# A change to a kernel

A Trainium2 kernel in Tile for eight cores. Each change is traced through the code before it is run; then its result is given, and at the end why.

## The inputs

From the reference program:

~~~python
D_MODEL = 2048
BATCH = 1
SEQ = 256
DEPTH = 1
ATT_HEAD_DIM = 64
ATT_Q_HEADS = 16
ATT_KV_HEADS = 4
ATT_GROUP = ATT_Q_HEADS // ATT_KV_HEADS
WINDOW = 128
ATT_BLOCK = WINDOW
ATT_WIDTH = ATT_Q_HEADS * ATT_HEAD_DIM
KV_WIDTH = ATT_KV_HEADS * ATT_HEAD_DIM
POOL_WINDOWS = (2, 4, 8, 16)
POOL_GROUPS = len(POOL_WINDOWS)
POOL_WIDTH = D_MODEL // 2
POOL_GROUP_DIM = POOL_WIDTH // POOL_GROUPS
D_INNER = D_MODEL
SSM_HEAD_DIM = 64
SSM_HEADS = D_INNER // SSM_HEAD_DIM
SSM_GROUPS = 4
HEADS_PER_GROUP = SSM_HEADS // SSM_GROUPS
D_STATE = 128
CONV_K = 4
CHUNK = 128
CONV_CH = D_INNER + 2 * SSM_GROUPS * D_STATE
N_BRANCH = 3
D_FF = -(-8 * D_MODEL // (3 * 256)) * 256
EPS = 1e-6
IN_WIDTHS = (ATT_WIDTH, KV_WIDTH, KV_WIDTH, POOL_WIDTH, D_INNER, CONV_CH, SSM_HEADS, N_BRANCH * D_MODEL)
IN_COLS = sum(IN_WIDTHS)
kernel_name = 'hybrid_gated_swa_pool_ssd_block'
_drawn_inputs = setup_float32
def setup_float32(seed: int = 0) -> dict:
    key = jax.random.key(0)
    ks = jax.random.split(key, 24)
    f32 = jnp.float32
    def nrm(k, shape, scale):
        return jax.random.normal(k, shape, f32) * scale
    dt0 = jnp.exp(jax.random.uniform(ks[6], (DEPTH, SSM_HEADS), f32, np.log(1e-3), np.log(1e-1)))
    dt_bias = dt0 + jnp.log(-jnp.expm1(-dt0))
    a_log = jnp.log(jax.random.uniform(ks[7], (DEPTH, SSM_HEADS), f32, 1.0, 16.0))
    return {
        'x': nrm(ks[0], (BATCH, SEQ, D_MODEL), 1.0),
        'ln1_w': 1.0 + nrm(ks[1], (DEPTH, D_MODEL), 0.05),
        'w_in': nrm(ks[2], (DEPTH, D_MODEL, IN_COLS), D_MODEL ** -0.5),
        'attn_sink': nrm(ks[3], (DEPTH, ATT_Q_HEADS), 0.5),
        'conv_w': nrm(ks[4], (DEPTH, CONV_K, CONV_CH), CONV_K ** -0.5),
        'conv_b': nrm(ks[5], (DEPTH, CONV_CH), 0.02),
        'dt_bias': dt_bias,
        'a_log': a_log,
        'd_skip': 1.0 + nrm(ks[8], (DEPTH, SSM_HEADS), 0.1),
        'ssm_norm_w': 1.0 + nrm(ks[9], (DEPTH, D_INNER), 0.05),
        'pool_w': nrm(ks[10], (DEPTH, POOL_GROUPS, POOL_GROUP_DIM, POOL_GROUP_DIM), POOL_GROUP_DIM ** -0.5),
        'pool_scale': 1.0 + nrm(ks[11], (DEPTH, POOL_WIDTH), 0.1),
        'w_attn_br': nrm(ks[12], (DEPTH, ATT_WIDTH, D_MODEL), ATT_WIDTH ** -0.5),
        'w_pool_br': nrm(ks[13], (DEPTH, POOL_WIDTH, D_MODEL), POOL_WIDTH ** -0.5),
        'w_ssm_br': nrm(ks[14], (DEPTH, D_INNER, D_MODEL), D_INNER ** -0.5),
        'w_out': nrm(ks[15], (DEPTH, D_MODEL, D_MODEL), D_MODEL ** -0.5),
        'ln2_w': 1.0 + nrm(ks[16], (DEPTH, D_MODEL), 0.05),
        'w_gate_up': nrm(ks[17], (DEPTH, D_MODEL, 2 * D_FF), D_MODEL ** -0.5),
        'w_down': nrm(ks[18], (DEPTH, D_FF, D_MODEL), D_FF ** -0.5),
        'final_w': 1.0 + nrm(ks[19], (D_MODEL,), 0.05),
    }
def setup_float32(seed=0):
    import zlib
    import numpy as np
    out = dict(_drawn_inputs(seed))
    spreads = {}
    factors = {'attn_sink': 8.0, 'conv_b': 4.188}
    for name, (base, spread) in spreads.items():
        noise = np.random.default_rng([zlib.crc32(name.encode()), seed]).standard_normal(out[name].shape)
        drawn = base * np.exp(spread * noise) if base else spread * noise
        out[name] = __import__('jax').numpy.asarray(drawn.astype(out[name].dtype))
    for name, factor in factors.items():
        out[name] = (out[name] * factor).astype(out[name].dtype)
    return out
def setup_inputs():
    return {k: jnp.asarray(v).astype(jnp.bfloat16) for k, v in setup_float32(0).items()}
~~~

## The kernel

This version passes the check below. Parts that the changes do not touch are left out, as marked.

~~~python
import numpy as np
import ml_dtypes
from concourse import mybir
import concourse.bass as bass
from concourse.replica_groups import PhysicalAddress, get_dma_mask_from_physical, logical_to_physical_core_id
ALL = ("core_a", "core_b", "hbm")
P = 128
BF = mybir.dt.bfloat16
F32 = mybir.dt.float32
ACTF = mybir.ActivationFunctionType
OP = mybir.AluOpType
EPS = 1e-6
NEG = -1e30
def input_shard_spec():
    return {
        "w_attn_br": (None, None, ALL),
        "w_pool_br": (None, None, ALL),
        "w_ssm_br": (None, None, ALL),
        "w_out": (None, None, ALL),
        "w_down": (None, None, ALL),
        "ln2_w": (None, ALL),
        "ssm_norm_w": (None, ALL),
# ... lines 23 to 44 left out
def kernel(tc, ins, outs):
    nc = tc.nc
    T = nc.tensor
    V = nc.vector
    A = nc.scalar
    G = nc.gpsimd
    S = nc.sync
# ... lines 52 to 55 left out
    pid = nc.sync.partition_id()
# ... lines 57 to 65 left out
    ):
        def ps(shape=(P, 512), dt=F32, tag="ps"):
            return pp.tile(list(shape), dt, name=tag, tag=tag, bufs=5 if tag == "ps" else 3)
        def wtile(name, cols, tag=None, k=16):
            return wp.tile([P, k, cols], BF, name=name, tag=tag or name)
        cst = cp.tile([P, 8 * P], BF, name="cst")
# ... lines 72 to 75 left out
        amask = cst[:, 512:896]
        ones = cst[:, 896:1024]
        A.dma_start(out=cst[:, 0:256], in_=ctab[:, :])
        vr1 = cp.tile([16, P], BF, name="vr1")
        G.dma_start(out=vr1[:], in_=ins["ln1_w"][0].rearrange("(k p) -> k p", p=P))
        sqd = cp.tile([P, 2], F32, name="sqd")
        V.memset(sqd[:, 0:1], 1.0)
        V.memset(ones, 1.0)
        epsc = cp.tile([P, 1], F32, name="epsc")
        V.memset(epsc[:], EPS)
        eps4 = cp.tile([P, 1], F32, name="eps4")
        V.memset(eps4[:], 4 * EPS)
        A.preload_act_table_set("natural_log_exp_and_others")
        zw = cp.tile([P, 256], BF, name="zw", tag="fw")
        V.memset(zw[:], 0.0)
        pairv = pidv // 2
        zs = cp.tile([P, 2], BF, name="zs")
        V.tensor_copy(zs[:], zw[:, ds(pairv * 2, 2)])
        pwm = ps((P, 256), tag="pj")
        def warm(n):
            for i in range(n):
                T.matmul(pwm[:], ones, zw[:], start=True, stop=True)
        warm(11)
        x_sb = kp.tile([P, 2, 2048], BF, name="x_sb", tag="big", bufs=1)
        xr_ = ins["x"][0].rearrange("(b p) d -> p b d", p=P)
        win = ins["w_in"][0].rearrange("(k p) c -> p k c", p=P)
        pair = pid // 2
        par = pid % 2
        def load(dst, src, pieces):
            k = src.shape[1]
            n = {4: 5, 2: 3 if k == 8 else 2}.get(pieces, pieces)
            cuts = [i * k // n for i in range(n + 1)]
            for a, b in zip(cuts, cuts[1:]):
                S.dma_start(out=dst[:, a:b, :], in_=src[:, a:b, :])
        def load_x(c):
            S.dma_start(out=x_sb[:, :, c * 512:(c + 1) * 512], in_=xr_[:, :, c * 512:(c + 1) * 512])
        w_xs = wtile("w_xs", 256, "s0")
        def load_xs(c):
            S.dma_start(out=w_xs[:, 4 * c:4 * c + 4, :], in_=win[:, 4 * c:4 * c + 4, ds(pid * 256 + 4608, 256)])
        load_x(0)
        load_x(1)
        load_xs(0)
        load_x(2)
        load_xs(1)
        load_x(3)
        load_xs(2)
        load_xs(3)
        zg = wtile("zg", 1024, "L")
        w_z = zg[:, :, 0:256]
        w_bc = wtile("w_bc", 128)
        w_dt = wtile("w_dt", 32, k=2)
        S.dma_start(out=w_dt[:], in_=ins["w_in"][0][ds(pid * 256, 256), 7680:7712].rearrange("(k p) c -> p k c", p=P))
        load(w_bc, win[:, :, ds(par * 512 + pair * 128 + 6656, 128)], 4)
        load(w_z, win[:, :, ds(pid * 256 + 2560, 256)], 4)
        w_f2 = wtile("w_f2", 320, "f2")
        load(w_f2[:, :, 0:64], win[:, :, ds(pair * 64 - par * 256 + 1280, 64)], 2)
        load(w_f2[:, :, 64:320], win[:, :, ds(pair * 256 - par * 1536 + 1536, 256)], 4)
        w_g = [zg[:, :, 256 * (i + 1):256 * (i + 2)] for i in range(3)]
        def load_g(br):
            load(w_g[br], win[:, :, ds(pid * 256 + (7712 + br * 2048), 256)], 4)
        load_g(0)
        load_g(1)
        hj = cp.tile([P, 8], BF, name="hj")
        wgu_ = ins["w_gate_up"][0].rearrange("(k p) c -> p k c", p=P)
        nhalf = cp.tile([P, 8], F32, name="nhalf")
        G.memset(nhalf[:], -0.5)
        vra = cp.tile([15, P], BF, name="vra")
        vrb = cp.tile([5, P], BF, name="vrb")
# ... lines 144 to 149 left out
        G.dma_start(out=vra[12:14, :], in_=cb_[0, ds(pidg * 256, 256)].rearrange("(j p) -> j p", p=P))
        G.dma_start(out=vra[8:12, :], in_=cw[:, ds(bcg_off, 128)])
        G.dma_start(out=vra[14:15, :], in_=cb_[:, ds(bcg_off, 128)])
        smalls = cp.tile([P, 14], BF, name="smalls")
        G.dma_start(out=smalls[:, 0:4], in_=ins["dt_bias"][0].partition_broadcast(P))
        G.dma_start(out=smalls[:, 4:8], in_=ins["a_log"][0].partition_broadcast(P))
        G.dma_start(out=smalls[:, 8:12], in_=ins["d_skip"][0].partition_broadcast(P))
        G.dma_start(out=smalls[:, 12:14], in_=ins["attn_sink"][0].partition_broadcast(P))
        G.dma_start(out=vrb[0:2, :], in_=ins["ssm_norm_w"][0].rearrange("(j p) -> j p", p=P))
        G.dma_start(out=vrb[2:4, :], in_=ins["ln2_w"][0].rearrange("(j p) -> j p", p=P))
        G.dma_start(out=vrb[4:5, :], in_=ins["pool_scale"][:, ds(pidg * 128, 128)])
        band = cp.tile([P, 384], BF, name="band")
        G.dma_start(out=band[:], in_=btab[ds(pidg, 1), :, :].rearrange("o p c -> (o p) c"))
        xr = kp.tile([P, 3, 260], BF, name="xr")
        G.memset(xr[:, :, 0:3], 0.0)
        def gbuf(name, shape, dt=BF):
            return cp.tile(shape, dt, name=name, tag=name)
        hT = cp.tile([P, 16, 256], BF, name="hT", tag="hT")
        BC = gbuf("BC", [P, 2, 256])
        ap_g = gbuf("ap_g", [P, 2, 8, 256])
        attg = ap_g[:, 0]
        pqx = gbuf("pqx", [P, 2, 512])
        dtg = gbuf("dtg", [P, 8, 8], F32)
        kvx = gbuf("kvx", [P, 2, 128])
        ymg = ap_g[:, 1]
        ssmg = gbuf("ssmg", [P, 8, 512])
        mrgg = gbuf("mrgg", [P, 2, 8, 2, 128])
        h2g = gbuf("h2g", [P, 2, 8, 2, 128])
        ssqg = gbuf("ssqg", [P, 8, 2], F32)
        sq2g = gbuf("sq2g", [P, 8, 2], F32)
        sq3g = gbuf("sq3g", [P, 2, 8], F32)
        shared = [BC[:], attg, pqx[:], kvx[:], dtg[:], ymg, ssmg[:], ssqg[:], *[g[:, th].rearrange("p r j t -> p r (j t)") for g in (mrgg, h2g) for th in range(2)], sq2g[:]]
        AGP = "R p f -> S p R f"
        with tc.collective(replica_groups=[list(range(8))], shared_outs=shared, sems=len(shared)) as cc:
            free_sems = list(cc.sems)
            def gather(dst, src):
                s = free_sems.pop(0)
                inc = cc.remote_dma_broadcast_einops(dst, src, remote_sem=s, repeat=AGP)
                cc.wait_inc(s, inc, acquire=[dst])
            def pair_exchange(dst, src):
                s = free_sems.pop(0)
                n = 0
                for arm in tc.SwitchCoreId([mybir.EngineType.Pool], n=128):
                    rank = arm.logical % 8
                    me = int(arm) % 128
                    n = 0
                    for r in (rank ^ 1, rank):
                        to = logical_to_physical_core_id(arm.logical - rank + r, arm.node_id_4)
                        pa = PhysicalAddress.from_phys(to, node_id=arm.node_id_4)
                        mask = get_dma_mask_from_physical(me, to)
                        n += mask.bit_count()
                        cc.remote_dma(dst[:, rank % 2], src, remote_sem=s, pid=pa.pnc, routing_id=pa.rid, dma_engine_mask=mask)
                cc.wait_inc(s, n, acquire=[dst])
            ss1 = kp.tile([P, 2, 4], F32, name="ss1")
            ln1c = cp.tile([P, 16], F32, name="ln1c")
            pxs = ps((P, 2, 256), tag="pj")
            def pair_mm(p, wt, k0, k1):
                for k in range(k0, k1):
                    for j in range(2):
                        T.matmul(p[:, j, :], wt[:, k, j * 128:(j + 1) * 128], hT[:, k, :], start=(k == 0 and j == 0), stop=(k == 15 and j == 1))
            def stats(c):
                cs = slice(c * 512, (c + 1) * 512)
                junka = kp.tile([P, 512], BF, name="junka", tag="j1")
                A.activation(junka[:], x_sb[:, 0, cs], ACTF.Square, accum_out=ss1[:, 0, c:c + 1])
                junkv = kp.tile([P, 512], BF, name="junkv", tag="j2")
                V.scalar_tensor_tensor(junkv[:], x_sb[:, 1, cs], 1.0, x_sb[:, 1, cs], OP.mult, OP.mult,
                                       accum_out=ss1[:, 1, c:c + 1])
            pts = {}
            def transp(c):
                pts[c] = [ps((P, 2, 256), BF) for _ in range(2)]
                for kk in range(4):
                    for b in range(2):
                        k = c * 4 + kk
                        T.transpose(pts[c][kk // 2][:, kk % 2, b * 128:(b + 1) * 128], x_sb[:, b, k * 128:(k + 1) * 128], ident)
            def evac(c):
                V.tensor_tensor(hT[:, c * 4:c * 4 + 2, :], pts[c][0][:], ln1c[:, c * 4:c * 4 + 2].unsqueeze(2).to_broadcast([P, 2, 256]), OP.mult)
                for kk in range(2, 4):
                    k = c * 4 + kk
                    A.activation(hT[:, k, :], pts[c][1][:, kk - 2, :], ACTF.Copy, scale=ln1c[:, k:k + 1])
            pv = ps((P, 64), BF, tag="pj")
            T.transpose(pv[:, 0:16], vr1[:], ident[0:16, 0:16])
# ... lines 231 to 243 left out
            hTo = kp.tile([P, 2, 256], BF, name="hTo")
# ... lines 245 to 252 left out
            dts = kp.tile([P, 8, 2, 4], F32, name="dts")
            A.copy(dts[:].rearrange("p r b h -> p b r h"), pdt[:].rearrange("p b (r h) -> p b r h", h=4))
            s_dt = free_sems.pop(0)
            inc = cc.remote_dma_broadcast_einops(dtg[:], dts[:].rearrange("p r b h -> p r (b h)"), remote_sem=s_dt, rearrange="R P S F -> S P R F")
            cc.wait_inc(s_dt, inc, acquire=[dtg[:]])
            pair_mm(pxs, w_xs, 12, 16)
            def diag_rows(name, r, n):
                hi = kp.tile([P, n, 128], BF, name=name + "h", tag="dgh")
                lo = kp.tile([P, n, 128], BF, name=name + "l", tag="dgl")
                for b in range(n):
                    V.tensor_scalar(hi[:, b, :], ident, r[:, b:b + 1], None, OP.mult)
                    V.scalar_tensor_tensor(lo[:, b, :], ident, r[:, b:b + 1], hi[:, b, :], OP.mult, OP.subtract)
                return hi, lo
            def bcast_rows(hi, lo):
                p = ps((P, 256))
                T.matmul(p[:], ones, hi[:], start=True, stop=False)
                T.matmul(p[:], ones, lo[:], start=False, stop=True)
                return p
            ms = kp.tile([P, 2], F32, name="ms")
            V.tensor_reduce(ms[:], ss1[:], mybir.AxisListType.X, OP.add)
            sd = kp.tile([P, 2], F32, name="sd")
            A.activation(sd[:], ms[:], ACTF.Ln, bias=epsc[:], scale=1.0 / 2048)
            rstd1 = kp.tile([P, 2], F32, name="rstd1")
# ... lines 276 to 279 left out
            pbc = ps((P, 256), tag="pj")
            def bc_mm(k0, k1):
                for k in range(k0, k1):
                    T.matmul(pbc[:], w_bc[:, k, :], hT[:, k, :], start=(k == 0), stop=(k == 15))
            bc_mm(0, 12)
            prb = bcast_rows(dh, dl)
            r1B = kp.tile([P, 256], F32, name="r1B")
            A.copy(r1B[:], prb[:])
            aexp = cp.tile([P, 4], F32, name="aexp")
# ... lines 289 to 291 left out
            pz = ps((P, 2, 256), tag="pj")
            pair_mm(pz, w_z, 0, 16)
            pwd = cp.tile([P, 1], F32, name="pwd")
# ... lines 295 to 300 left out
            vca = cp.tile([P, 16], F32, name="vca")
            V.tensor_copy(vca[:, 0:15], pva[:, 0:15])
            hv = cp.tile([P, 16], F32, name="hv")
            V.tensor_scalar(hv[:, 0:15], vca[:, 0:15], 0.5, None, OP.mult)
            def r1x(n):
                return r1B[:].unsqueeze(1).to_broadcast([P, n, 256])
            V.tensor_tensor(xr[:, 0:2, 3:259], pxs[:], r1x(2), OP.mult)
            V.tensor_tensor(xr[:, 2, 3:259], pbc[:], r1B[:], OP.mult)
            xcT = kp.tile([P, 3, 256], BF, name="xcT")
            accs, ths = {}, {}
            def conv_acc(i):
                acc = accs[i] = kp.tile([P, 256], F32, name="acc", tag=f"acc{i}")
                V.tensor_scalar(acc[:], xr[:, i, 0:256], hv[:, 4 * i:4 * i + 1], hv[:, 12 + i:13 + i], OP.mult, OP.add)
                for kk in range(1, 4):
                    V.scalar_tensor_tensor(acc[:], xr[:, i, kk:kk + 256], hv[:, 4 * i + kk:4 * i + kk + 1], acc[:], OP.mult, OP.add)
                th = ths[i] = kp.tile([P, 256], BF, name="thc", bufs=3)
                A.activation(th[:], acc[:], ACTF.Tanh)
            def conv_fin(i):
                V.scalar_tensor_tensor(xcT[:, i, :], ths[i][:], 1.0, accs[i][:], OP.add, OP.mult)
            pvb = ps((P, 64), BF)
            T.transpose(pvb[:, 0:5], vrb[:], ident[0:5, 0:5])
            kvm = kp.tile([P, 2, 64], BF, name="kvm")
            u_sb = kp.tile([P, 2, 256], BF, name="u_sb")
            pf = [ps((P, 320), tag="pj") for _ in range(2)]
# ... lines 325 to 332 left out
            dsum = kp.tile([P, 8], F32, name="dsum")
            V.tensor_reduce(dsum[:], dtg[:].rearrange("p r f -> p f r"), mybir.AxisListType.X, OP.add)
            dtr = kp.tile([P, 2, 4], F32, name="dtr")
            for b in range(2):
                V.scalar_tensor_tensor(dtr[:, b, :], dsum[:, 4 * b:4 * b + 4], rstd1[:, b:b + 1], smalls[:, 0:4], OP.mult, OP.add)
            ab = kp.tile([P, 8], F32, name="ab")
# ... lines 339 to 341 left out
            ex = kp.tile([P, 8], F32, name="ex")
            A.activation(ex[:], ab[:], ACTF.Exp, scale=-1.0)
            lg = kp.tile([P, 8], F32, name="lg")
# ... lines 345 to 348 left out
            zp = kp.tile([P, 2, 256], F32, name="zp")
            V.tensor_tensor(zp[:], pz[:], r1x(2), OP.mult)
            thz = kp.tile([P, 2, 256], BF, name="thz")
            A.activation(thz[:], zp[:], ACTF.Tanh, scale=0.5)
            dt_ = kp.tile([P, 2, 4], F32, name="dt_")
            V.scalar_tensor_tensor(dt_[:].rearrange("p b h -> p (b h)"), dtf, 0.0, lg[:], OP.max, OP.add)
            dta = kp.tile([P, 2, 4], BF, name="dta")
            for b in range(2):
                V.scalar_tensor_tensor(dta[:, b, :], dt_[:, b, :], -1.0, aexp[:], OP.mult, OP.mult)
            R = []
            for b, E in ((0, V), (1, G)):
                r = kp.tile([P, 4, 128], BF, name=f"R{b}", tag=f"R{b}")
# ... lines 361 to 370 left out
            zz = kp.tile([P, 2, 256], F32, name="zz", tag="f2z")
            V.scalar_tensor_tensor(zz[:], thz[:], 1.0, zp[:], OP.add, OP.mult)
            vcb = cp.tile([P, 12], F32, name="vcb")
            V.tensor_copy(vcb[:, 0:5], pvb[:, 0:5])
            dcol = cp.tile([P, 2], F32, name="dcol")
            V.tensor_copy(dcol[0:64, :], smalls[0:64, 8:12:2])
            V.tensor_copy(dcol[64:128, :], smalls[64:128, 9:12:2])
            nsk = cp.tile([P, 2, 2], F32, name="nsk")
            V.tensor_scalar(nsk[:], smalls[:, 12:14].unsqueeze(2).to_broadcast([P, 2, 2]), -1.0, None, OP.mult)
            gate = cp.tile([P, 3, 2, 256], BF, name="gate")
            pgt = {}
            def gate_mm(br, k0, k1):
                if k0 == 0:
                    pgt[br] = ps((P, 2, 256), tag="pj")
                pair_mm(pgt[br], w_g[br], k0, k1)
            def gate_fin(br):
                gp = kp.tile([P, 2, 256], F32, name="gp2", tag="zp")
                V.tensor_tensor(gp[:], pgt[br][:], r1x(2), OP.mult)
                A.activation(gate[:, br], gp[:], ACTF.Tanh, scale=0.5)
# ... lines 390 to 399 left out
            pqs = kp.tile([P, 512], BF, name="pqs")
            A.copy(pqs[:], pm[:])
            pair_exchange(pqx[:], pqs[:])
            pw = cp.tile([P, 2, 128], BF, name="pw")
# ... lines 404 to 407 left out
            qT = kp.tile([P, 256], BF, name="qT")
# ... lines 409 to 414 left out
            cbs = kp.tile([P, 2, 128], BF, name="cbs")
            V.tensor_tensor(cbs[:], pcb[:], tri.unsqueeze(1).to_broadcast([P, 2, 128]), OP.mult)
            b_nat = kp.tile([P, 128], BF, name="b_nat")
            A.copy(b_nat[:], pb[:])
            xdt = kp.tile([P, 2, 4, 64], BF, name="xdt")
# ... lines 420 to 424 left out
            dte = kp.tile([P, 4], F32, name="dte")
            A.activation(dte[:], pde[:], ACTF.Exp)
            D = []
            for b in range(2):
                pse = ps((P, 4, 128))
                T.matmul(pse[:], lst, R[b][:], start=True, stop=True)
                dec = kp.tile([P, 4, 128], BF, name=f"dec{b}")
# ... lines 432 to 435 left out
            eac = kp.tile([P, 4, 128], BF, name="eac")
            A.activation(eac[:], pac[:], ACTF.Exp)
            xw = kp.tile([P, 4, 64], BF, name="xw")
            V.tensor_tensor(xw[:], xdt[:, 0], dte[:].unsqueeze(2).to_broadcast([P, 4, 64]), OP.mult)
            M = []
            for b in range(2):
                m = kp.tile([P, 4, 128], BF, name=f"M{b}", tag=f"R{b}")
                V.tensor_tensor(m[:], D[b][:], cbs[:, b, :].unsqueeze(1).to_broadcast([P, 4, 128]), OP.mult)
                M.append(m)
            cts = kp.tile([P, 4, 128], BF, name="cts")
# ... lines 446 to 449 left out
            prev = kp.tile([P, 256], BF, name="prev")
# ... lines 451 to 465 left out
            kT = kp.tile([P, 256], BF, name="kT")
            A.copy(kT[:], pkt[:])
            ys = kp.tile([P, 2, 256], F32, name="ys", tag="f1y")
            gT = kp.tile([P, 2, 256], BF, name="gT")
            gn = kp.tile([P, 2, 256], BF, name="gn")
# ... lines 471 to 479 left out
            w_s0 = wtile("w_s0", 256, k=8)
            load(w_s0, wsv[:, 0:8, :], 2)
            V.tensor_tensor(gT[:], ys[:], zz[:], OP.mult)
            sqt = kp.tile([P, 2, 256], BF, name="sqt")
# ... lines 484 to 493 left out
            mx = kp.tile([P, 2, 2], F32, name="mx")
            sk = kp.tile([P, 2, 2], F32, name="sk")
            den = kp.tile([P, 2, 2], F32, name="den")
            nmx = kp.tile([P, 2, 2], F32, name="nmx")
            pr = kp.tile([P, 2, 384], BF, name="pr")
# ... lines 499 to 507 left out
            ym = kp.tile([P, 256], BF, name="ym")
# ... lines 509 to 515 left out
            ssq = kp.tile([P, 2], F32, name="ssq")
            V.tensor_copy(ssq[:], psq[:])
            gather(ssqg[:], ssq[:])
            w_s1 = wtile("w_s1", 256, k=8)
# ... lines 520 to 525 left out
            esk = kp.tile([P, 2, 2], F32, name="esk")
# ... lines 527 to 529 left out
            rin = kp.tile([P, 2, 2], F32, name="rin")
            V.reciprocal(rin[:], den[:])
            pr2 = kp.tile([P, 2, 384], BF, name="pr2")
            for h in range(2):
                V.tensor_scalar(pr2[:, h, 0:128], pr[:, h, 0:128], rin[:, h, 0:1], None, OP.mult)
                V.tensor_scalar(pr2[:, h, 128:384], pr[:, h, 128:384], rin[:, h, 1:2], None, OP.mult)
            gate_fin(1)
            gate_mm(2, 0, 6)
            ppt = ps((P, 6, 128), BF)
# ... lines 539 to 541 left out
            pT = kp.tile([P, 6, 128], BF, name="pT")
            V.tensor_copy(pT[:], ppt[:])
            gs = kp.tile([P, 4, 2], F32, name="gs")
            V.tensor_tensor(gs[:], ssqg[:, 0::2, :], ssqg[:, 1::2, :], OP.add)
            gs2 = kp.tile([P, 8], F32, name="gs2")
            V.tensor_scalar(gs2[:], gs[:].rearrange("p g b -> p (g b)"), 1.0 / 512, 4 * EPS, OP.mult, OP.add)
            grs = kp.tile([P, 8], F32, name="grs")
            G.tensor_tensor(grs[:], gs2[:], nhalf[:], OP.pow)
            rB = kp.tile([P, 4, 256], BF, name="rB")
            dgs = []
            for g2 in range(2):
                dg = kp.tile([P, 4, 128], BF, name="dg", bufs=2)
                V.tensor_tensor(dg[:], ident.unsqueeze(1).to_broadcast([P, 4, 128]), grs[:, 4 * g2:4 * g2 + 4].unsqueeze(2).to_broadcast([P, 4, 128]), OP.mult)
                dgs.append(dg)
            gate_mm(2, 6, 11)
            pat = ps((P, 256))
            for h in range(2):
                o = slice(h * 64, h * 64 + 64)
                T.matmul(pat[o, 0:128], kvx[:, 0, 0:64], pT[:, 3 * h, :], start=True, stop=True)
                T.matmul(pat[o, 128:256], kvx[:, 0, 0:64], pT[:, 3 * h + 1, :], start=True, stop=False)
                T.matmul(pat[o, 128:256], kvx[:, 0, 64:128], pT[:, 3 * h + 2, :], start=False, stop=True)
            gate_mm(2, 11, 16)
            attT = kp.tile([P, 256], BF, name="attT")
            A.copy(attT[:], pat[:])
            gather(attg, attT[:])
            w_o = wtile("w_o", 256, "s0")
            A.copy(w_o[:, 0, 0:1], attT[:, 0:1])
            load(w_o, ins["w_out"][0].rearrange("(k p) c -> p k c", p=P), 4)
            g01t = wtile("g01t", 256, "f2")
            g01, g01b = g01t[:, 0:8], g01t[:, 8:16]
            load(g01t, wgu_[:, :, ds(pid * 704, 256)], 4)
            xsl = cp.tile([P, 2, 256], BF, name="xsl")
            G.tensor_copy(xsl[:], x_sb[:, :, ds(pidg * 256, 256)])
            id2 = cp.tile([P, P], BF, name="id2")
            G.tensor_scalar(id2[:], ident, 2.0, None, OP.mult)
            for g2 in range(2):
                prb = ps((P, 4, 128))
                T.matmul(prb[:], ones, dgs[g2][:], start=True, stop=True)
                A.copy(rB[:, 2 * g2:2 * g2 + 2, :], prb[:].rearrange("p (g b) t -> p g (b t)", b=2))
            gate_fin(2)
            mA = kp.tile([P, 2, 256], F32, name="mA", tag="f1y")
            mB = kp.tile([P, 2, 256], F32, name="mB", tag="f2z")
            def branch(w, rhs, ts):
                n = ts.stop - ts.start
                p = ps((P, 2, n))
                for j in range(2):
                    for r in range(8):
                        T.matmul(p[:, j, :], w[:, r, j * 128:(j + 1) * 128], rhs[:, r, ts], start=(r == 0), stop=(r == 7))
                return p
            p = branch(w_pb, ymg, slice(0, 256))
            po = [ps((P, 2, 128), tag="pj") for _ in range(2)]
            ssn = kp.tile([P, 16, 256], BF, name="ssn", tag="big", bufs=1)
            ssv = ssmg[:].rearrange("p r (j t) -> p (r j) t", j=2)
            def ssn_mul(E, th, groups):
                for g in groups:
                    o = ssn[:, 4 * g:4 * g + 4, th * 128:th * 128 + 128]
                    E.tensor_tensor(o, ssv[:, 4 * g:4 * g + 4, th * 128:th * 128 + 128],
                                    rB[:, g, th * 128:th * 128 + 128].unsqueeze(1).to_broadcast([P, 4, 128]), OP.mult)
            ssn_mul(V, 0, range(4))
            ssn_mul(V, 1, range(4))
            V.scalar_tensor_tensor(mA[:], gate[:, 1], 1.0, p[:], OP.add, OP.mult)
            mT = kp.tile([P, 2, 2, 128], BF, name="mT")
            for th in range(2):
                ts = slice(th * 128, th * 128 + 128)
                p = branch(w_ab, attg, ts)
                V.scalar_tensor_tensor(mB[:, :, ts], gate[:, 0, :, ts], 1.0, p[:], OP.add, OP.mult)
                V.tensor_tensor(mA[:, :, ts], mA[:, :, ts], mB[:, :, ts], OP.add)
                p = ps((P, 2, 128))
                for r in range(16):
                    for j in range(2):
                        T.matmul(p[:, j, :], (w_s0 if r < 8 else w_s1)[:, r % 8, j * 128:(j + 1) * 128], ssn[:, r, ts], start=(r == 0 and j == 0), stop=(r == 15 and j == 1))
                V.scalar_tensor_tensor(mB[:, :, ts], gate[:, 2, :, ts], 1.0, p[:], OP.add, OP.mult)
                V.tensor_tensor(mT[:, th], mA[:, :, ts], mB[:, :, ts], OP.add)
                gather(mrgg[:, th].rearrange("p r j t -> p r (j t)"), mT[:, th].rearrange("p j t -> p (j t)"))
                if th == 0:
                    u01a = wtile("u01a", 256, "u01", 8)
                    V.tensor_copy(u01a[:, 0, 0:1], mT[:, 0, 0, 0:1])
                    load(u01a, wgu_[:, 0:8, ds(pid * 704 + 5632, 256)], 2)
            h2 = kp.tile([P, 2, 2, 128], BF, name="h2")
            x2 = kp.tile([P, 2, 2, 128], BF, name="x2")
            sq2 = kp.tile([P, 2, 2, 128], BF, name="sq2")
            ln2b = vcb[:, 2:4].unsqueeze(2).to_broadcast([P, 2, 128])
            for th in range(2):
                for j in range(2):
                    T.matmul(po[th][:, j, :], xsl[:, th, j * 128:(j + 1) * 128], id2[:], start=(j == 0), stop=False)
                for j in range(2):
                    for k in range(16):
                        T.matmul(po[th][:, j, :], w_o[:, k, j * 128:(j + 1) * 128], mrgg[:, th, k // 2, k % 2, :], start=False, stop=(j == 1 and k == 15))
                V.tensor_tensor(h2[:, th], po[th][:], ln2b, OP.mult)
                gather(h2g[:, th].rearrange("p r j t -> p r (j t)"), h2[:, th].rearrange("p j t -> p (j t)"))
                if th == 0:
                    u01b = wtile("u01b", 256, "u01b", 8)
                    V.tensor_copy(u01b[:, 0, 0:1], h2[:, 0, 0, 0:1])
                    load(u01b, wgu_[:, 8:16, ds(pid * 704 + 5632, 256)], 2)
                if th == 1:
                    gru = wtile("gru", 1024, "L")
                    V.tensor_copy(gru[:, 0, 0:1], h2[:, 1, 0, 0:1])
                    load(gru[:, :, 0:448], wgu_[:, :, ds(pid * 704 + 256, 448)], 8)
                    load(gru[:, :, 512:960], wgu_[:, :, ds(pid * 704 + 5632 + 256, 448)], 8)
                A.activation(sq2[:, th], po[th][:], ACTF.Square)
                A.activation(x2[:, th], po[th][:], ACTF.Copy, scale=0.5)
            psq2 = ps((P, 2))
            for b in range(2):
                for j in range(2):
                    T.matmul(psq2[:, b:b + 1], sq2[:, b, j, :], ones[:, 0:1], start=(j == 0), stop=(j == 1))
            ssq2 = kp.tile([P, 2], F32, name="ssq2")
            V.tensor_copy(ssq2[:], psq2[:])
            gather(sq2g[:], ssq2[:])
            gr = gru[:, :, 0:512]
            ur = gru[:, :, 512:1024]
            wd = ins["w_down"][0].rearrange("(r q) c -> q r c", r=8)
            dn01 = wtile("dn01", 256, "s0")
            dn = [dn01[:, 0:8], dn01[:, 8:16], None, None, None]
            load(dn[0], wd[0:128, :, :], 2)
            load(dn[1], wd[128:256, :, :], 2)
            def load_dn(f, tag, gate_ap):
                V.tensor_tensor(hj[:, 2 + f:3 + f], gate_ap, dn_old[tag][:, 0, 0:1], OP.mult)
                dn[f] = wtile(f"dn{f}", 256, tag, k=8)
                load(dn[f], wd[f * 128:(f + 1) * 128, :, :], 2)
            dn_old = {"w_s0": w_s0, "w_s1": w_s1, "w_pb": w_pb}
            x3t = kp.tile([P, 2, 8, 256], BF, name="x3t", tag="big", bufs=1)
            G.memset(x3t[:], 0.0)
            G.memset(sq3g[:], 0.0)
            def gproj(wt, c0):
                p = ps((P, 256), tag="pj")
                for k in range(16):
                    w = wt[k // 8][:, k % 8, c0:c0 + 128] if isinstance(wt, tuple) else wt[:, k, c0:c0 + 128]
                    T.matmul(p[:].rearrange("p (h t) -> p h t", h=2), w, h2g[:, :, k // 2, k % 2, :], start=(k == 0), stop=(k == 15))
                return p
            pgs = [ps((P, 256)) for _ in range(4)]
            for th in range(2):
                for f in range(4):
                    for k in range(16):
                        w = ((g01, g01b), (u01a, u01b))[f // 2][k // 8]
                        T.matmul(pgs[f][:, th * 128:th * 128 + 128], w[:, k % 8, (f % 2) * 128:(f % 2) * 128 + 128],
                                 h2g[:, th, k // 2, k % 2, :], start=(k == 0), stop=(k == 15))
            r2a = kp.tile([P, 2], F32, name="r2a")
            V.tensor_reduce(r2a[:], sq2g[:].rearrange("p r b -> p b r"), mybir.AxisListType.X, OP.add)
            V.tensor_scalar(r2a[:], r2a[:], 1.0 / 2048, 4 * EPS, OP.mult, OP.add)
            r2 = kp.tile([P, 2], F32, name="r2")
            G.tensor_tensor(r2[:], r2a[:], nhalf[:, 0:2], OP.pow)
            dh, dl = diag_rows("d2", r2, 2)
            prb = bcast_rows(dh, dl)
            r2B = kp.tile([P, 256], F32, name="r2B")
            A.copy(r2B[:], prb[:])
            r2H = kp.tile([P, 256], F32, name="r2H")
            A.activation(r2H[:], prb[:], ACTF.Copy, scale=0.5)
            actg = []
            for i, t in enumerate(("ap_g", "hT", "ssmg")):
                at = cp.tile([P, 2, 8, 256], BF, name=f"act{i}", tag=t)
                actg += [at[:, 0], at[:, 1]]
            x3g = [x3t[:, b] for b in range(2)]
            shared2 = [*actg[:5], actg[5][0:64], *x3g, sq3g[:]]
        with tc.collective(replica_groups=[list(range(8))], shared_outs=shared2, sems=len(shared2) + 1, stream="ffn") as cc:
            free_sems = list(cc.sems)
            def gate_act(pg, n):
                gs_ = kp.tile([P, 256], BF, name="gs_", bufs=3)
                V.tensor_tensor(gs_[0:n, :], pg, r2B[0:n, :], OP.mult)
                th = kp.tile([P, 256], BF, name="thf", bufs=2)
                A.activation(th[0:n, :], gs_[0:n, :], ACTF.Tanh, scale=0.5)
                a1 = kp.tile([P, 256], BF, name="a1", bufs=4)
                V.scalar_tensor_tensor(a1[0:n, :], th[0:n, :], 1.0, gs_[0:n, :], OP.add, OP.mult)
                return a1
            def up_act(a1, pu, n, ft):
                us = kp.tile([P, 256], BF, name="us", bufs=3)
                V.tensor_tensor(us[0:n, :], pu, r2H[0:n, :], OP.mult)
                ac = kp.tile([P, 256], BF, name="ac", bufs=4)
                V.tensor_tensor(ac[0:n, :], a1[0:n, :], us[0:n, :], OP.mult)
                gather(actg[ft][0:n], ac[0:n, :])
                return ac
            a1s = [gate_act(pgs[f][:], 128) for f in range(2)]
# ... lines 713 to 715 left out
            for f in range(3):
                pg = gproj(gr, f * 128)
                a1s.append(gate_act(pg[:], 128))
            G.tensor_copy(gru[:, :, 448:512], gru[:, :, 896:960])
            ac = up_act(a1s[0], gproj(ur, 0)[:], 128, 2)
            load_dn(2, "w_s0", ac[:, 0:1])
            load_dn(3, "w_s1", ac[:, 1:2])
            p5 = gproj(gr, 384)
            a1 = gate_act(p5[0:64, :], 64)
            up_act(a1, p5[64:128, :], 64, 5)
            for f in range(1, 3):
                pu = gproj(ur, f * 128)
                ac = up_act(a1s[f], pu[:], 128, 2 + f)
                if f == 1:
# ... lines 730 to 733 left out
                    load_dn(4, "w_pb", ac[:, 0:1])
            S.dma_start(out=actg[5][64:128, 0::2, :], in_=actg[5][0:64, 1::2, :])
            fw = cp.tile([P, 256], BF, name="fw", tag="fw")
            S.dma_start(out=fw[:], in_=ins["final_w"][:].partition_broadcast(P))
            A.activation(sqd[:, 1:2], sqd[:, 0:1], ACTF.Sqrt)
            pd = [ps((P, 256)) for _ in range(2)]
            for b in range(2):
                for j in range(2):
                    T.matmul(pd[b][:, j * 128:(j + 1) * 128], x2[:, b, j, :], ident, start=(j == 0), stop=False)
            outv = out[0].rearrange("(b p) d -> b p d", p=P)
            ot2 = cp.tile([P, 2, 2048], BF, name="ot2", tag="mrgg")
            def send_rank0(b, y3, s3):
                sy, sq = free_sems.pop(0), free_sems.pop(0)
                for arm in tc.SwitchCoreId([mybir.EngineType.Pool], n=128):
                    rank = arm.logical % 8
                    me = int(arm) % 128
                    phys = [logical_to_physical_core_id(arm.logical - rank + r, arm.node_id_4) for r in range(8)]
                    pa = PhysicalAddress.from_phys(phys[0], node_id=arm.node_id_4)
                    mask = get_dma_mask_from_physical(me, phys[0])
                    to = dict(pid=pa.pnc, routing_id=pa.rid, dma_engine_mask=mask)
                    cc.remote_dma(x3g[b][:, rank, :], y3, remote_sem=sy, **to)
                    cc.remote_dma(sq3g[:, b, rank:rank + 1], s3, remote_sem=sq, **to)
                    if rank == 0:
                        total = sum(get_dma_mask_from_physical(p, me).bit_count() for p in phys)
                        cc.wait_inc(sy, total, acquire=[x3g[b]])
                        cc.wait_inc(sq, total, acquire=[sq3g[:, b, :]])
            def finish(b):
                t3 = kp.tile([P, 1], F32, name="t3", bufs=2)
                V.tensor_reduce(t3[:], sq3g[:, b, :], mybir.AxisListType.X, OP.add)
                s3 = kp.tile([P, 1], F32, name="s3f", bufs=2)
                A.activation(s3[:], t3[:], ACTF.Sqrt, bias=epsc[:], scale=1.0 / 2048)
                r3 = kp.tile([P, 1], F32, name="r3", bufs=2)
                V.reciprocal(r3[:], s3[:])
                xf = x3g[b].rearrange("p r c -> p (r c)")
                for c0, c1 in ((0, 768), (768, 1536)):
                    V.tensor_scalar(ot2[:, b, c0:c1], xf[:, c0:c1], r3[:], None, OP.mult)
                    S.dma_start(out=outv[b][:, c0:c1], in_=ot2[:, b, c0:c1])
                A.activation(ot2[:, b, 1536:2048], xf[:, 1536:2048], ACTF.Copy, scale=r3[:])
                A.dma_start(out=outv[b][:, 1536:2048], in_=ot2[:, b, 1536:2048])
            def down(b, f, last=False):
                bs = slice(b * 128, (b + 1) * 128)
                if f == 5:
                    for q in range(4):
                        T.matmul(pd[b][:], actg[5][:, 2 * q, bs], dn5[:, q, :], start=False, stop=False)
                else:
                    for r in range(8):
                        T.matmul(pd[b][:], actg[f][:, r, bs], dn[f][:, r, :], start=False, stop=(last and r == 7))
            for f in (0, 1, 2, 3):
                for b in range(2):
                    down(b, f)
            for b in range(2):
                down(b, 5)
                down(b, 4, True)
                y3 = kp.tile([P, 256], BF, name="y3", bufs=2)
                V.tensor_tensor(y3[:], pd[b][:], fw[:], OP.mult)
                s3 = kp.tile([P, 1], F32, name="s3", bufs=2)
                junk = kp.tile([P, 256], BF, name="junk3", bufs=2)
                A.activation(junk[:], pd[b][:], ACTF.Square, accum_out=s3[:])
                send_rank0(b, y3[:], s3[:])
            for b in range(2):
                finish(b)
~~~

## The check

Each version is built for the chip and then run in the instruction-level simulator with its race detector on. The run must end, and the outputs must be finite and agree with the reference within bounds. A version can fail by a data race, a semaphore race, a deadlock, NaN or inf, wrong values, a read of memory that it has not written, or a refusal by the build. The simulator fills memory that was never written with NaN and refuses most reads of bytes that still belong to an earlier tile. Tile gives a tile its slot at its first write; tiles of one tag take their slots in the order in which the code first writes them, while other ready work may be reordered; a deadlock over slots is found when the kernel is built.

## Change 1, to the kernel above

~~~diff
--- before.py
+++ after.py
@@ -112,14 +112,10 @@
         w_xs = wtile("w_xs", 256, "s0")
         def load_xs(c):
             S.dma_start(out=w_xs[:, 4 * c:4 * c + 4, :], in_=win[:, 4 * c:4 * c + 4, ds(pid * 256 + 4608, 256)])
-        load_x(0)
-        load_x(1)
-        load_xs(0)
-        load_x(2)
-        load_xs(1)
-        load_x(3)
-        load_xs(2)
-        load_xs(3)
+        for c in range(4):
+            load_x(c)
+        for c in range(4):
+            load_xs(c)
         zg = wtile("zg", 1024, "L")
         w_z = zg[:, :, 0:256]
         w_bc = wtile("w_bc", 128)
@@ -177,7 +173,6 @@
         h2g = gbuf("h2g", [P, 2, 8, 2, 128])
         ssqg = gbuf("ssqg", [P, 8, 2], F32)
         sq2g = gbuf("sq2g", [P, 8, 2], F32)
-        sq3g = gbuf("sq3g", [P, 2, 8], F32)
         shared = [BC[:], attg, pqx[:], kvx[:], dtg[:], ymg, ssmg[:], ssqg[:], *[g[:, th].rearrange("p r j t -> p r (j t)") for g in (mrgg, h2g) for th in range(2)], sq2g[:]]
         AGP = "R p f -> S p R f"
         with tc.collective(replica_groups=[list(range(8))], shared_outs=shared, sems=len(shared)) as cc:
@@ -574,11 +569,6 @@
             G.tensor_copy(xsl[:], x_sb[:, :, ds(pidg * 256, 256)])
             id2 = cp.tile([P, P], BF, name="id2")
             G.tensor_scalar(id2[:], ident, 2.0, None, OP.mult)
-            for g2 in range(2):
-                prb = ps((P, 4, 128))
-                T.matmul(prb[:], ones, dgs[g2][:], start=True, stop=True)
-                A.copy(rB[:, 2 * g2:2 * g2 + 2, :], prb[:].rearrange("p (g b) t -> p g (b t)", b=2))
-            gate_fin(2)
             mA = kp.tile([P, 2, 256], F32, name="mA", tag="f1y")
             mB = kp.tile([P, 2, 256], F32, name="mB", tag="f2z")
             def branch(w, rhs, ts):
@@ -589,7 +579,11 @@
                         T.matmul(p[:, j, :], w[:, r, j * 128:(j + 1) * 128], rhs[:, r, ts], start=(r == 0), stop=(r == 7))
                 return p
             p = branch(w_pb, ymg, slice(0, 256))
-            po = [ps((P, 2, 128), tag="pj") for _ in range(2)]
+            for g2 in range(2):
+                prb = ps((P, 4, 128))
+                T.matmul(prb[:], ones, dgs[g2][:], start=True, stop=True)
+                A.copy(rB[:, 2 * g2:2 * g2 + 2, :], prb[:].rearrange("p (g b) t -> p g (b t)", b=2))
+            gate_fin(2)
             ssn = kp.tile([P, 16, 256], BF, name="ssn", tag="big", bufs=1)
             ssv = ssmg[:].rearrange("p r (j t) -> p (r j) t", j=2)
             def ssn_mul(E, th, groups):
@@ -606,47 +600,41 @@
                 p = branch(w_ab, attg, ts)
                 V.scalar_tensor_tensor(mB[:, :, ts], gate[:, 0, :, ts], 1.0, p[:], OP.add, OP.mult)
                 V.tensor_tensor(mA[:, :, ts], mA[:, :, ts], mB[:, :, ts], OP.add)
-                p = ps((P, 2, 128))
-                for r in range(16):
-                    for j in range(2):
-                        T.matmul(p[:, j, :], (w_s0 if r < 8 else w_s1)[:, r % 8, j * 128:(j + 1) * 128], ssn[:, r, ts], start=(r == 0 and j == 0), stop=(r == 15 and j == 1))
-                V.scalar_tensor_tensor(mB[:, :, ts], gate[:, 2, :, ts], 1.0, p[:], OP.add, OP.mult)
-                V.tensor_tensor(mT[:, th], mA[:, :, ts], mB[:, :, ts], OP.add)
+                for j in range(2):
+                    p = ps((P, 128))
+                    for r in range(16):
+                        T.matmul(p[:], (w_s0 if r < 8 else w_s1)[:, r % 8, j * 128:(j + 1) * 128], ssn[:, r, ts], start=(r == 0), stop=(r == 15))
+                    V.scalar_tensor_tensor(mB[:, j, ts], gate[:, 2, j, ts], 1.0, p[:], OP.add, OP.mult)
+                    V.tensor_tensor(mT[:, th, j, :], mA[:, j, ts], mB[:, j, ts], OP.add)
                 gather(mrgg[:, th].rearrange("p r j t -> p r (j t)"), mT[:, th].rearrange("p j t -> p (j t)"))
                 if th == 0:
                     u01a = wtile("u01a", 256, "u01", 8)
-                    V.tensor_copy(u01a[:, 0, 0:1], mT[:, 0, 0, 0:1])
+                    V.tensor_copy(u01a[:, 0, 0:1], mT[:, 0, 1, 0:1])
                     load(u01a, wgu_[:, 0:8, ds(pid * 704 + 5632, 256)], 2)
             h2 = kp.tile([P, 2, 2, 128], BF, name="h2")
             x2 = kp.tile([P, 2, 2, 128], BF, name="x2")
             sq2 = kp.tile([P, 2, 2, 128], BF, name="sq2")
-            ln2b = vcb[:, 2:4].unsqueeze(2).to_broadcast([P, 2, 128])
             for th in range(2):
+                po = [ps((P, 128), tag="pj"), ps((P, 128), tag="ps" if th else "pj")]
                 for j in range(2):
-                    T.matmul(po[th][:, j, :], xsl[:, th, j * 128:(j + 1) * 128], id2[:], start=(j == 0), stop=False)
+                    T.matmul(po[j][:], xsl[:, th, j * 128:(j + 1) * 128], id2[:], start=True, stop=False)
                 for j in range(2):
                     for k in range(16):
-                        T.matmul(po[th][:, j, :], w_o[:, k, j * 128:(j + 1) * 128], mrgg[:, th, k // 2, k % 2, :], start=False, stop=(j == 1 and k == 15))
-                V.tensor_tensor(h2[:, th], po[th][:], ln2b, OP.mult)
+                        T.matmul(po[j][:], w_o[:, k, j * 128:(j + 1) * 128], mrgg[:, th, k // 2, k % 2, :], start=False, stop=(k == 15))
+                    V.tensor_scalar(h2[:, th, j, :], po[j][:], vcb[:, 2 + j:3 + j], None, OP.mult)
                 gather(h2g[:, th].rearrange("p r j t -> p r (j t)"), h2[:, th].rearrange("p j t -> p (j t)"))
                 if th == 0:
                     u01b = wtile("u01b", 256, "u01b", 8)
-                    V.tensor_copy(u01b[:, 0, 0:1], h2[:, 0, 0, 0:1])
+                    V.tensor_copy(u01b[:, 0, 0:1], h2[:, 0, 1, 0:1])
                     load(u01b, wgu_[:, 8:16, ds(pid * 704 + 5632, 256)], 2)
                 if th == 1:
                     gru = wtile("gru", 1024, "L")
-                    V.tensor_copy(gru[:, 0, 0:1], h2[:, 1, 0, 0:1])
+                    V.tensor_copy(gru[:, 0, 0:1], h2[:, 1, 1, 0:1])
                     load(gru[:, :, 0:448], wgu_[:, :, ds(pid * 704 + 256, 448)], 8)
                     load(gru[:, :, 512:960], wgu_[:, :, ds(pid * 704 + 5632 + 256, 448)], 8)
-                A.activation(sq2[:, th], po[th][:], ACTF.Square)
-                A.activation(x2[:, th], po[th][:], ACTF.Copy, scale=0.5)
-            psq2 = ps((P, 2))
-            for b in range(2):
                 for j in range(2):
-                    T.matmul(psq2[:, b:b + 1], sq2[:, b, j, :], ones[:, 0:1], start=(j == 0), stop=(j == 1))
-            ssq2 = kp.tile([P, 2], F32, name="ssq2")
-            V.tensor_copy(ssq2[:], psq2[:])
-            gather(sq2g[:], ssq2[:])
+                    A.activation(sq2[:, th, j, :], po[j][:], ACTF.Square)
+                    A.activation(x2[:, th, j, :], po[j][:], ACTF.Copy, scale=0.5)
             gr = gru[:, :, 0:512]
             ur = gru[:, :, 512:1024]
             wd = ins["w_down"][0].rearrange("(r q) c -> q r c", r=8)
@@ -659,18 +647,27 @@
                 dn[f] = wtile(f"dn{f}", 256, tag, k=8)
                 load(dn[f], wd[f * 128:(f + 1) * 128, :, :], 2)
             dn_old = {"w_s0": w_s0, "w_s1": w_s1, "w_pb": w_pb}
-            x3t = kp.tile([P, 2, 8, 256], BF, name="x3t", tag="big", bufs=1)
+            x3t = kp.tile([P, 2, 8, 129], F32, name="x3t", tag="big", bufs=1)
             G.memset(x3t[:], 0.0)
-            G.memset(sq3g[:], 0.0)
             def gproj(wt, c0):
                 p = ps((P, 256), tag="pj")
                 for k in range(16):
                     w = wt[k // 8][:, k % 8, c0:c0 + 128] if isinstance(wt, tuple) else wt[:, k, c0:c0 + 128]
                     T.matmul(p[:].rearrange("p (h t) -> p h t", h=2), w, h2g[:, :, k // 2, k % 2, :], start=(k == 0), stop=(k == 15))
                 return p
+            def sq2_sum():
+                psq2 = ps((P, 2))
+                for b in range(2):
+                    for j in range(2):
+                        T.matmul(psq2[:, b:b + 1], sq2[:, b, j, :], ones[:, 0:1], start=(j == 0), stop=(j == 1))
+                ssq2 = kp.tile([P, 2], F32, name="ssq2")
+                V.tensor_copy(ssq2[:], psq2[:])
+                gather(sq2g[:], ssq2[:])
             pgs = [ps((P, 256)) for _ in range(4)]
             for th in range(2):
                 for f in range(4):
+                    if th == 0 and f == 2:
+                        sq2_sum()
                     for k in range(16):
                         w = ((g01, g01b), (u01a, u01b))[f // 2][k // 8]
                         T.matmul(pgs[f][:, th * 128:th * 128 + 128], w[:, k % 8, (f % 2) * 128:(f % 2) * 128 + 128],
@@ -691,7 +688,7 @@
                 at = cp.tile([P, 2, 8, 256], BF, name=f"act{i}", tag=t)
                 actg += [at[:, 0], at[:, 1]]
             x3g = [x3t[:, b] for b in range(2)]
-            shared2 = [*actg[:5], actg[5][0:64], *x3g, sq3g[:]]
+            shared2 = [*actg[:5], actg[5][0:64], *x3g]
         with tc.collective(replica_groups=[list(range(8))], shared_outs=shared2, sems=len(shared2) + 1, stream="ffn") as cc:
             free_sems = list(cc.sems)
             def gate_act(pg, n):
@@ -742,33 +739,29 @@
                     T.matmul(pd[b][:, j * 128:(j + 1) * 128], x2[:, b, j, :], ident, start=(j == 0), stop=False)
             outv = out[0].rearrange("(b p) d -> b p d", p=P)
             ot2 = cp.tile([P, 2, 2048], BF, name="ot2", tag="mrgg")
-            def send_rank0(b, y3, s3):
-                sy, sq = free_sems.pop(0), free_sems.pop(0)
+            def send_rank0(b, y3):
+                sy = free_sems.pop(0)
                 for arm in tc.SwitchCoreId([mybir.EngineType.Pool], n=128):
                     rank = arm.logical % 8
                     me = int(arm) % 128
                     phys = [logical_to_physical_core_id(arm.logical - rank + r, arm.node_id_4) for r in range(8)]
                     pa = PhysicalAddress.from_phys(phys[0], node_id=arm.node_id_4)
                     mask = get_dma_mask_from_physical(me, phys[0])
-                    to = dict(pid=pa.pnc, routing_id=pa.rid, dma_engine_mask=mask)
-                    cc.remote_dma(x3g[b][:, rank, :], y3, remote_sem=sy, **to)
-                    cc.remote_dma(sq3g[:, b, rank:rank + 1], s3, remote_sem=sq, **to)
+                    cc.remote_dma(x3g[b][:, rank, :], y3, remote_sem=sy, pid=pa.pnc, routing_id=pa.rid, dma_engine_mask=mask)
                     if rank == 0:
                         total = sum(get_dma_mask_from_physical(p, me).bit_count() for p in phys)
                         cc.wait_inc(sy, total, acquire=[x3g[b]])
-                        cc.wait_inc(sq, total, acquire=[sq3g[:, b, :]])
             def finish(b):
                 t3 = kp.tile([P, 1], F32, name="t3", bufs=2)
-                V.tensor_reduce(t3[:], sq3g[:, b, :], mybir.AxisListType.X, OP.add)
+                V.tensor_reduce(t3[:], x3g[b][:, :, 128:129].rearrange("p r o -> p (r o)"), mybir.AxisListType.X, OP.add)
                 s3 = kp.tile([P, 1], F32, name="s3f", bufs=2)
                 A.activation(s3[:], t3[:], ACTF.Sqrt, bias=epsc[:], scale=1.0 / 2048)
                 r3 = kp.tile([P, 1], F32, name="r3", bufs=2)
                 V.reciprocal(r3[:], s3[:])
-                xf = x3g[b].rearrange("p r c -> p (r c)")
-                for c0, c1 in ((0, 768), (768, 1536)):
-                    V.tensor_scalar(ot2[:, b, c0:c1], xf[:, c0:c1], r3[:], None, OP.mult)
-                    S.dma_start(out=outv[b][:, c0:c1], in_=ot2[:, b, c0:c1])
-                A.activation(ot2[:, b, 1536:2048], xf[:, 1536:2048], ACTF.Copy, scale=r3[:])
+                for r0, r1 in ((0, 3), (3, 6)):
+                    V.tensor_scalar(ot2[:, b, r0 * 256:r1 * 256].rearrange("p (r c) -> p r c", c=256), x3g[b][:, r0:r1, 0:128].bitcast(BF), r3[:], None, OP.mult)
+                    S.dma_start(out=outv[b][:, r0 * 256:r1 * 256], in_=ot2[:, b, r0 * 256:r1 * 256])
+                A.activation(ot2[:, b, 1536:2048].rearrange("p (r c) -> p r c", c=256), x3g[b][:, 6:8, 0:128].bitcast(BF), ACTF.Copy, scale=r3[:])
                 A.dma_start(out=outv[b][:, 1536:2048], in_=ot2[:, b, 1536:2048])
             def down(b, f, last=False):
                 bs = slice(b * 128, (b + 1) * 128)
@@ -784,11 +777,10 @@
             for b in range(2):
                 down(b, 5)
                 down(b, 4, True)
-                y3 = kp.tile([P, 256], BF, name="y3", bufs=2)
-                V.tensor_tensor(y3[:], pd[b][:], fw[:], OP.mult)
-                s3 = kp.tile([P, 1], F32, name="s3", bufs=2)
+                y3 = kp.tile([P, 129], F32, name="y3", bufs=2)
                 junk = kp.tile([P, 256], BF, name="junk3", bufs=2)
-                A.activation(junk[:], pd[b][:], ACTF.Square, accum_out=s3[:])
-                send_rank0(b, y3[:], s3[:])
+                A.activation(junk[:], pd[b][:], ACTF.Square, accum_out=y3[:, 128:129])
+                V.tensor_tensor(y3[:, 0:128].bitcast(BF), pd[b][:], fw[:], OP.mult)
+                send_rank0(b, y3[:])
             for b in range(2):
                 finish(b)
~~~

### Trace

1. The diff in order.
   - Load order: four `load_x`, then four `load_xs`. Same regions, same queue.
   - `sq3g` and its memset are removed.
   - The `prb`/`rB` loop and `gate_fin(2)` move behind `branch(w_pb, ...)`.
   - `po` is no longer allocated ahead. It becomes two `[P,128]` tiles per `th` (pj,pj, then pj,ps).
   - The ssm branch is split by `j` into `[P,128]` tiles.
   - The one-column copies that gate loads read `j=1`.
   - `h2` comes from `tensor_scalar` with `vcb[:, 2+j:3+j]`.
   - `sq2`, `x2` are made per `j`.
   - `psq2`/`ssq2`/gather move into `sq2_sum()`, called at `th==0, f==2`.
   - `x3t` becomes F32 `[P,2,8,129]`, and `shared2` loses one entry.
   - `send_rank0` sends one tile; `finish` reads column 128 and bitcasts columns 0:128.
   - `y3` becomes F32 `[P,129]`.

2. Loads. `load_x(c)` for c=0..3 writes x_sb columns 0:512 up to 1536:2048. `load_xs(c)` writes w_xs k rows 0:4 up to 12:16. Before and after, all eight regions are written once. `pair_mm(pxs, w_xs, 12, 16)` reads rows 12..15, written by c=3. Only timing changes.

3. Does any reader of `sq3g` remain? The printed readers were its memset, `shared2`, the second `remote_dma`, its wait and the `tensor_reduce`. All are changed in the diff. Nothing printed names it any more.

4. Moved `rB`. PE now issues `branch(w_pb, ymg)` (16 matmuls), then two `prb` matmuls. The branch waits for the ymg gather. Could cores wait on each other? That gather's source `ym` is made before `dgs`, and no send of it depends on `rB`. `rB` is first read in `ssn_mul(V, 0, ...)`, after both `A.copy` lines. The ps tag now has `p`, `prb`, `prb`: three of five, with the older `ppt` released by the `pT` copy and `pat` by the `attT` copy. `p` stays live until `V.scalar_tensor_tensor(mA...)`, behind the ssn multiplies, which need `rB`. ACT has to free both prb tiles and needs nothing from `p`. No cycle. `pgt[2]` is freed by `gate_fin(2)`, with no demand for pj before it.

5. The ssm loop for th=0.
   - ps order: branch `p` for attention, ssm j=0, ssm j=1. Each tile is 512 B in its own bank.
   - `start=(r == 0), stop=(r == 15)` gives one group per bank, so no shared zero region.
   - DVE reads j=0 while PE writes j=1, in different banks.
   - `mB[:, j, ts]` is overwritten after `mA` has absorbed the old `mB[:, :, ts]`. Tile tracks that on one tensor.
   - `gate[:, 2, j, ts]` is `[P,128]`, matching `p`.
   - `mT[:, th, j, :]` is complete for j=0,1 before the gather reads `mT[:, th]`.
   - The `u01a` marker now reads `mT[:, 0, 1, 0:1]`, already written.

6. Output projection. For th=0, po = pj,pj. The identity matmuls use `start=True, stop=False` for j=0 and j=1. Could the second start clear the first group's bits? Per the Trainium skill's "PSUM — Partial Sum Buffer", a first matmul clears its whole bank, but two live tiles occupy separate banks here, so both groups survive. Then k=0..15 accumulate with `start=False`, and k==15 stops each. For th=1, po[0] takes the third pj slot and po[1] a ps slot, with the ssm tiles read by DVE beforehand. `Square` and `Copy` on ACT read the same bank as DVE's `tensor_scalar`; Tile serialises two engines on one bank of a tensor.

7. `vcb[:, 2+j:3+j]` is F32 `[P,1]`. `vcb[:, 0:5]` comes from `pvb`, whose columns 2:4 are the vrb rows holding `ln2_w`. j=0 gives column 2 and j=1 column 3, as `ln2b` did. One PSUM tensor input and one pointer scalar are legal.

8. `sq2_sum`. First-write order in ps: po[1] of th=1, pgs0, pgs1, psq2, pgs2, pgs3. That is six for five slots, so pgs3 takes what po[1] frees after its two activations. Does that release wait on something behind pgs3? ACT's reads need only po and, for `sq2`/`x2`, no foreign slot. It closes. The next ps user is `prb` in `bcast_rows("d2")`: four pgs are live until `gate_act`, and the fifth slot comes from psq2, released by `V.tensor_copy(ssq2[:], psq2[:])`. `prb` depends on the sq2g gather, and every core issues that before waiting. So there is exactly enough room.

9. psq2 has two sequential groups in one bank, b=0 finished before b=1 starts. Clearing bits leaves the data intact. PE interposes them between pgs[1] and pgs[2], both in other banks. `sq2[:, 1]` is written before PE reaches this point by dependency.

10. Pool order: `G.memset(x3t)` now precedes the sq2g gather. The memset waits for the "big" slot, freed by the last ssn read at th=1 of the ssm matmuls, which comes before all h2 work on PE. Local and finite, so no cross-core cycle.

11. Semaphores. First collective: `shared` has 8+4+1 = 13 entries, still one pop each. Second: shared2 = 5+1+2 = 8, `sems` = 9. Pops: six gathers through `up_act` (lines 713 to 715 are left out, presumably fts 0 and 1) plus one per b, total 8. The old count was 6+4 = 10 of 10. One semaphore is spare and the pop list cannot run dry. Each `sy` has one wait, `total` summed over eight senders with one DMA each, matching the send count.

12. Space. x3t is 2*8*129*4 = 8256 B against 8192 for the tag: 64 B more. y3 grows from 512 to 516 B, twice, and the s3 pair and sq3g disappear. Growth is negligible.

13. y3 bytes. `y3[:, 0:128].bitcast(BF)` is 256 bf16, written from `pd[b]` (256) times `fw` (256). `accum_out=y3[:, 128:129]` fills the remaining word. All 516 B are written before the send. Could moving bf16 pairs as F32 make a NaN? An F32 is NaN only when its upper bf16 half has an all-ones exponent, and finite halves never have it. The DMA does not cast.

14. Receive. `x3g[b][:, rank, :]` is `[P,129]`, for ranks 0..7 at words 0, 129, ..., 903. `acquire=[x3g[b]]` covers column 128 too. On ranks other than 0 the memset zeros are read: sum 0, sqrt(eps) nonzero, reciprocal finite.

15. Views in `finish`. `x3g[b][:, :, 128:129].rearrange("p r o -> p (r o)")` merges r (step 129, count 8) with o (count 1). A count-1 dim makes the merge well defined with step 129; a strict builder might test 129 == 1 and refuse. The Trainium skill does not say. `x3g[b][:, 0:3, 0:128].bitcast(BF)` is `[P,3,256]` with row step 258; the inner run is contiguous and 516 B is 4-aligned. Outputs are `[P,3,256]` for r 0:3 and 3:6, and `[P,2,256]` for 6:8, covering 0:2048. Values match the old bf16 `y3`.

16. No fault follows from the printed lines. The riskiest new accesses are the strided views in `finish`; their contents are closed by `cc.wait_inc(sy, total, acquire=[x3g[b]])`, leaving only builder acceptance as residue. The tight ps count is closed by the `ssq2` copy. The forecast is a pass, with refusal by the build as the main alternative.

Verdict before the run: it passes the check (chance of passing: 83 in 100).

### Result

The version passed the check.

## Why change 1 passed

A near version produced NaN or inf:

~~~text
concourse.bass_interp.WorkerFailure: Worker process crashed during simulation: 2 (exit code 1), 4 (exit code 1), 5 (exit code 1)
Worker 2 raised bass_rust.NonfiniteError: y3_2364 has 1 nan elements, 0.0030281007751937986%
(The other workers' errors are in this exception's `raised`, and on stderr.)
~~~

From that version to this one:

~~~diff
--- before.py
+++ after.py
@@ -648,5 +648,5 @@
                 load(dn[f], wd[f * 128:(f + 1) * 128, :, :], 2)
             dn_old = {"w_s0": w_s0, "w_s1": w_s1, "w_pb": w_pb}
-            x3t = kp.tile([P, 2, 8, 258], BF, name="x3t", tag="big", bufs=1)
+            x3t = kp.tile([P, 2, 8, 129], F32, name="x3t", tag="big", bufs=1)
             G.memset(x3t[:], 0.0)
             def gproj(wt, c0):
@@ -754,5 +754,5 @@
             def finish(b):
                 t3 = kp.tile([P, 1], F32, name="t3", bufs=2)
-                V.tensor_reduce(t3[:], x3g[b][:, :, 256:258].bitcast(F32).rearrange("p r o -> p (r o)"), mybir.AxisListType.X, OP.add)
+                V.tensor_reduce(t3[:], x3g[b][:, :, 128:129].rearrange("p r o -> p (r o)"), mybir.AxisListType.X, OP.add)
                 s3 = kp.tile([P, 1], F32, name="s3f", bufs=2)
                 A.activation(s3[:], t3[:], ACTF.Sqrt, bias=epsc[:], scale=1.0 / 2048)
@@ -760,7 +760,7 @@
                 V.reciprocal(r3[:], s3[:])
                 for r0, r1 in ((0, 3), (3, 6)):
-                    V.tensor_scalar(ot2[:, b, r0 * 256:r1 * 256].rearrange("p (r c) -> p r c", c=256), x3g[b][:, r0:r1, 0:256], r3[:], None, OP.mult)
+                    V.tensor_scalar(ot2[:, b, r0 * 256:r1 * 256].rearrange("p (r c) -> p r c", c=256), x3g[b][:, r0:r1, 0:128].bitcast(BF), r3[:], None, OP.mult)
                     S.dma_start(out=outv[b][:, r0 * 256:r1 * 256], in_=ot2[:, b, r0 * 256:r1 * 256])
-                A.activation(ot2[:, b, 1536:2048].rearrange("p (r c) -> p r c", c=256), x3g[b][:, 6:8, 0:256], ACTF.Copy, scale=r3[:])
+                A.activation(ot2[:, b, 1536:2048].rearrange("p (r c) -> p r c", c=256), x3g[b][:, 6:8, 0:128].bitcast(BF), ACTF.Copy, scale=r3[:])
                 A.dma_start(out=outv[b][:, 1536:2048], in_=ot2[:, b, 1536:2048])
             def down(b, f, last=False):
@@ -778,8 +778,8 @@
                 down(b, 5)
                 down(b, 4, True)
-                y3 = kp.tile([P, 258], BF, name="y3", bufs=2)
+                y3 = kp.tile([P, 129], F32, name="y3", bufs=2)
                 junk = kp.tile([P, 256], BF, name="junk3", bufs=2)
-                A.activation(junk[:], pd[b][:], ACTF.Square, accum_out=y3[:, 256:258].bitcast(F32))
-                V.tensor_tensor(y3[:, 0:256], pd[b][:], fw[:], OP.mult)
+                A.activation(junk[:], pd[b][:], ACTF.Square, accum_out=y3[:, 128:129])
+                V.tensor_tensor(y3[:, 0:128].bitcast(BF), pd[b][:], fw[:], OP.mult)
                 send_rank0(b, y3[:])
             for b in range(2):
~~~

The risky spot is `y3`, one tile holding 256 bf16 values and one fp32 sum of squares, so the type under which it is checked matters. The passing version declares it `kp.tile([P, 129], F32, ...)`, and the sum is one whole element, `y3[:, 128:129]`. The other 128 words are pairs of bf16. Such a word is a nonfinite fp32 only if its upper half has an all-ones exponent, which a finite bf16 never has.

The near version declared `[P, 258]` BF and wrote the sum through `y3[:, 256:258].bitcast(F32)`. The low half of a finite fp32 is arbitrary mantissa bits and can read as a bf16 NaN. The message fits: 1 NaN of 128 × 258 = 33024 elements is 0.003028 %. The message names no column, but the passing run leaves only such a low half: the diff keeps the same values and bytes, a NaN among the 256 products would show in the upper half of an fp32 word or in rank 0's outputs, and the upper half of a finite sum never has an all-ones exponent. `x3t`, which receives the same bytes, changes type with it.

The deciding rule fits the message's percentage, which counts 258 elements per partition, and the repair: where finiteness is tested on an operand that is read, it is in the dtype of the view it is read through, and the send reads `y3[:]` without a bitcast, so in the declared dtype. The bytes are the same in both layouts, and the passing run shows that the sum itself is finite. What the near version does on a chip was not run.

Completeness holds too: both writes fill all 516 B before `send_rank0(b, y3[:])`, and `cc.wait_inc(sy, total, acquire=[x3g[b]])` covers the sum's column.

The trace in hindsight. Step 13 decided it: it asked whether bf16 pairs viewed as F32 could make a NaN and closed this with the upper-half argument, which is what separates this version from the near one. Step 16 ranked the strided views in `finish` as riskiest instead.

Step 5 is false in "Each tile is 512 B in its own bank": the attention `p` is `ps((P, 2, n))` with n = 128, so 2 × 128 × 4 = 1024 B; only the two ssm tiles are 512 B. All fit one bank, so nothing changes.

Step 11 rested partly on left-out lines for two of its six gathers. Step 15 left open whether the builder takes the one-column rearrange; the pass settles that.

To carry over. When a change packs bf16 values and an fp32 value into one tile, check finiteness in the dtype of each view through which the tile is read, which is the declared dtype only where the read takes no bitcast: a finite fp32 seen as two bf16 halves can show a NaN, while finite bf16 pairs seen as fp32 cannot.
